# A change to a kernel

A Trainium2 kernel in Tile. Each change is traced through the code before it is run; then its result is given, and at the end why.

## The inputs

From the reference program:

~~~python
D_MODEL = 1024
BATCH = 1
SEQ = 256
DEPTH = 2
N_A_LAYERS = (DEPTH + 1) // 2
N_B_LAYERS = DEPTH - N_A_LAYERS
HEAD_DIM = 64
N_HEADS = D_MODEL // HEAD_DIM
N_KV = 4
GQA_R = N_HEADS // N_KV
KV_DIM = N_KV * HEAD_DIM
NUM_BUCKETS = 32
MAX_DISTANCE = 2048
CMP_BLOCK = 32
CMP_STRIDE = 16
CMP_HIDDEN = 256
SEL_BLOCK = 64
SEL_TOPN = 8
SEL_Q_CHUNK = 16
FORCE_BONUS = 100.0
WIN = 256
BAND_BLOCK = 128
DILATIONS = ((128, 1), (512, 4), (2048, 16))
N_DIL = len(DILATIONS)
FFN_HIDDEN = -(-8 * D_MODEL // (3 * 256)) * 256
RMS_EPS = 1e-6
NEG_INF = -1e30
A_IN_DIM = D_MODEL + 6 * KV_DIM + 3 * N_HEADS
B_Q_DIM = N_DIL * D_MODEL
SHARED_KV_DIM = N_DIL * 2 * KV_DIM
DEPTH_2 = 1
CHUNK = 64
Q_BLOCK = 128
A_HEADS = 8
A_HEAD_DIM = 64
A_WIDTH = A_HEADS * A_HEAD_DIM
IDX_HEADS = 4
IDX_DIM = 64
TOPK_MAX = 256
REL_BUCKETS = 32
REL_MAX_DIST = 128
SSM_GROUPS = 16
SSM_GROUP_CH = 16
SSM_WIDTH = SSM_GROUPS * SSM_GROUP_CH
SSM_STATE = 64
DT_MIN = 0.001
DT_MAX = 0.1
MEM_TOKENS = 256
def setup_inputs(seed=0):
    out = dict(first_inputs(seed))
    for name, value in second_inputs(seed + 1).items():
        if name != "x":
            out[name + "_2"] = value
    return out
def setup_inputs(seed=0):
    import zlib
    import numpy as np
    out = dict(_drawn_inputs(seed))
    spreads = {}
    factors = {'a_b_gate': 2.858,
     'a_pe_k': 4.849,
     'kv_norm': 2.996,
     'ffn1_norm_2': 4.311,
     'mix_norm_2': 3.569,
     'a_q_gain_2': 8.0,
     'a_k_gain_2': 8.0,
     'ssm_lambda_re_2': 64.0,
     'ssm_lambda_im_2': 27.008,
     'ssm_log_dt_2': 29.76,
     'ssm_b_re_2': 38.496,
     'ssm_b_im_2': 37.824,
     'ssm_c_re_2': 39.936,
     'ssm_c_im_2': 36.856,
     'mem_norm_2': 8.0,
     'm_q_gain_2': 8.0,
     'm_k_gain_2': 8.0,
     'ffn2_norm_2': 7.12,
     'final_norm_2': 7.801,
     'rel_bias_2': 3.456}
    for name, (base, spread) in spreads.items():
        noise = np.random.default_rng([zlib.crc32(name.encode()), seed]).standard_normal(out[name].shape)
        drawn = base * np.exp(spread * noise) if base else spread * noise
        out[name] = __import__('jax').numpy.asarray(drawn.astype(out[name].dtype))
    for name, factor in factors.items():
        out[name] = (out[name] * factor).astype(out[name].dtype)
    return out
~~~

## The kernel

This version passes the check below. Parts that the changes do not touch are left out, as marked.

~~~python
import itertools
import math
from contextlib import ExitStack
import numpy as np
import concourse.bass as bass
import concourse.tile as tile
from concourse import mybir
from concourse.bass import ds, ts
F32 = mybir.dt.float32
F32R = mybir.dt.float32r
AF = mybir.ActivationFunctionType
ALU = mybir.AluOpType
AX = mybir.AxisListType
PSUM = bass.MemoryType.PSUM
P = 128
S = 256
D = 1024
KD = D // P
FF = 2816
KF = FF // P
EPS = 1e-6
BIG = 1e30
AHEAD = 400
BEHIND = 100
GAP = 20
WARM = 16
NU = 384
GAINS = [
    "norm_mix0", "norm_ffn0", "kv_norm", "norm_mix1", "norm_ffn1", "final_norm",
    "ffn1_norm_2", "mix_norm_2", "mem_norm_2", "ffn2_norm_2", "final_norm_2",
]
def _layout():
    off, n = {}, 0
    for g in GAINS:
        off[g] = n
        n += KD
    for name, w in (
        ("pe_k0", 16), ("pe_k1", 16), ("pe_v0", 16), ("pe_v1", 16),
# ... lines 39 to 46 left out
VOFF, NVEC = _layout()
NSOON = VOFF["lam_re"]
COFF = {}
# ... lines 50 to 53 left out
NCON = _n
def _bucket_causal(d):
    if d < 16:
        return d
    k = 0
    while k < 15 and d ** 16 >= 16 ** 16 * 2 ** (7 * (k + 1)):
        k += 1
    return 16 + k
def _bucket_both(r):
    n = abs(r)
    if n < 8:
        b = n
    else:
        k = 0
        while k < 7 and n * n >= 64 * 2 ** (k + 1):
            k += 1
        b = 8 + k
    return b + (16 if r > 0 else 0)
def _shape_consts():
    con = np.zeros((P, NCON), np.float32)
# ... lines 74 to 96 left out
def blocks(t):
    return t.rearrange("p (b q) -> p b q", b=2)
def flipped(t):
    return blocks(t)[:, :, ::-1]
class Builder:
    def __init__(self, ctx, tc, A):
# ... lines 103 to 105 left out
        self.cpool = e(tc.tile_pool(name="const", bufs=1))
        self.xpool = e(tc.tile_pool(name="xres", bufs=1))
        self.pad(e(tc.tile_pool(name="pad0", bufs=1)), 192)
        self.xs_pool = e(tc.tile_pool(name="xsplit", bufs=2))
        self.pad(e(tc.tile_pool(name="pad1", bufs=1)), 320)
        self.raw = e(tc.tile_pool(name="raw", bufs=4))
        self.wsp = e(tc.tile_pool(name="wsplit", bufs=4))
        self.tmp = e(tc.tile_pool(name="tmp", bufs=2))
        self.pad(e(tc.tile_pool(name="pad2", bufs=1)), 320)
        self.mm = e(tc.tile_pool(name="mm", bufs=2, space=PSUM))
        self.sc = e(tc.tile_pool(name="sc", bufs=2, space=PSUM))
        self.tr = e(tc.tile_pool(name="tr", bufs=2, space=PSUM))
        self.ov = e(tc.tile_pool(name="ov", bufs=2, space=PSUM))
# ... lines 119 to 121 left out
        self.vec = self.cpool.tile([P, NSOON], F32, name="vec")
        self.gains = self.cpool.tile([P, KD * len(GAINS)], F32, name="gains")
        nc.scalar.dma_start(self.gains, A["vec"][:, :KD * len(GAINS)])
        self.con = self.cpool.tile([P, NCON], F32, name="con")
        self.ident = self.con[:, COFF["ident"]:COFF["ident"] + P]
        self.ones = self.cpool.tile([P, P], F32, name="ones")
        nc.vector.memset(self.ones, 1.0)
        self.mhalf = self.cpool.tile([P, 16], F32, name="mhalf")
        nc.gpsimd.memset(self.mhalf, -0.5)
        for _ in range(WARM):
            nc.tensor.matmul(self.bank("mm")[:, :P], self.ones, self.ones, start=True, stop=True)
    def rest(self):
        self.nc.sync.dma_start(self.con, self.A["con"])
        self.nc.sync.dma_start(self.vec, self.A["vec"][:, :NSOON])
    def pad(self, pool, nbytes):
        self.nc.gpsimd.memset(pool.tile([P, nbytes // 4], F32, name="pad"), 0.0)
    def n(self, s):
        self.uid += 1
        return f"{s}_{self.uid}"
    def v(self, name, w):
        o = VOFF[name]
        return self.vec[:, o:o + w] if o < NSOON else self.vec2[:, o - NSOON:o - NSOON + w]
    def load(self, w, r0, kb, c0, cols, dst=None):
        nc = self.nc
        t = self.raw.tile([P, 8 * 256], F32, tag="raw", name=self.n("raw"))
        v = t[:, :kb * cols].rearrange("p (k c) -> p k c", c=cols)
        nc.sync.dma_start(v, w[r0:r0 + kb * P, c0:c0 + cols].rearrange("(k p) c -> p k c", p=P))
        return v
    def split(self, v, kb, cols):
        nc = self.nc
        h = self.wsp.tile([P, 1024], F32R, tag="wh", name=self.n("wh"))
        l = self.wsp.tile([P, 1024], F32R, tag="wl", name=self.n("wl"))
        hv = h[:, :kb * cols].rearrange("p (k c) -> p k c", c=cols)
        lv = l[:, :kb * cols].rearrange("p (k c) -> p k c", c=cols)
        nc.scalar.activation(hv, v, AF.Copy)
        nc.vector.tensor_tensor(lv, v, hv.bitcast(F32), ALU.subtract)
        return [(hv[:, k], lv[:, k]) for k in range(kb)]
    def units(self, w, K, c0, cols=256, step=8):
        kbs = [min(8, K // P - k) for k in range(0, K // P, 8)]
        raws, r0 = [], 0
        for kb in kbs:
            raws.append((self.load(w, r0, kb, c0, cols), kb))
            r0 += kb * P
        g = P
        while 2 * g <= cols and 2 * g * kbs[0] <= 1024:
            g *= 2
        for c in range(0, cols, g):
            hl = [u for v, kb in raws for k in range(0, kb, step) for u in self.split(v[:, k:min(k + step, kb), c:c + g], min(step, kb - k), g)]
            for i in range(0, g, P):
                yield [(h[:, i:i + P], l[:, i:i + P]) for h, l in hl]
    def ahead(self, units):
        first = next(units)
        return itertools.chain([first], units)
    def wide_units(self, w, K, c0, cols):
        res = []
        n = 1024 // cols
        for k0 in range(0, K // P, 2 * n):
            kb = min(2 * n, K // P - k0)
            v = self.load(w, k0 * P, kb, c0, cols)
            for k in range(0, kb, n):
                m = min(n, kb - k)
                res += self.split(v[:, k:k + m, :], m, cols)
        return res
    def mm3(self, ps, pairs):
        nc = self.nc
        n = len(pairs)
        for i, ((sh, sl), (mh, ml)) in enumerate(pairs):
            nc.tensor.matmul(ps, sh, mh, start=(i == 0), stop=False)
            nc.tensor.matmul(ps, sh, ml, start=False, stop=False)
            nc.tensor.matmul(ps, sl, mh, start=False, stop=(i == n - 1))
    def bank(self, tag):
        return getattr(self, tag).tile([P, 512], F32, tag=tag, name=self.n(tag))
    def take(self):
        tag = "mm"
        if self.wide:
            tag = ("mm", "sc", "tr", "mm", "sc", "tr", "ov")[self.turn % 7]
            self.turn += 1
        return self.bank(tag)
    def proj(self, unit, X):
        o = self.take()[:, :S]
        self.mm3(o, list(zip(unit, X)))
        return o
    def proj_tok(self, wide, X, tb, cols):
        o = self.take()[:, :cols]
        sl = slice(tb * P, tb * P + P)
        self.mm3(o, [((xh[:, sl], xl[:, sl]), w) for (xh, xl), w in zip(X, wide)])
        return o
    def split_act(self, src, name, k, pool=None, flip=False):
        nc = self.nc
        src = flipped(src) if flip else blocks(src)
        pool, pre = (pool, name) if pool else (self.xs_pool, "x")
        h = pool.tile([P, S], F32R, tag=f"{pre}h{k}", name=self.n(name + "h"))
        l = pool.tile([P, S], F32R, tag=f"{pre}l{k}", name=self.n(name + "l"))
        h3, l3 = blocks(h), blocks(l)
        nc.scalar.activation(h3, src, AF.Copy)
        nc.vector.tensor_tensor(l3, src, h3.bitcast(F32), ALU.subtract)
        return h, l
    def gain(self, name, k):
        return self.gains[:, VOFF[name] + k:VOFF[name] + k + 1]
    def gsplit(self, x, g, k):
        nc = self.nc
        h = self.xs_pool.tile([P, S], F32R, tag=f"xh{k}", name=self.n("xh"))
        l = self.xs_pool.tile([P, S], F32R, tag=f"xl{k}", name=self.n("xl"))
        nc.scalar.activation(h, x, AF.Copy, scale=g)
        nc.vector.scalar_tensor_tensor(l, x, g, h.bitcast(F32), ALU.mult, ALU.subtract)
        return h, l
    def sq_begin(self):
        return self.tmp.tile([P, 2, S], F32, tag="sqacc", name=self.n("sqacc"), bufs=1)
    def sq_add(self, acc, x, k, scale=1.0, split=False):
        nc = self.nc
        if k == 0:
            nc.scalar.activation(acc[:, 0], x, AF.Square, scale=scale)
        elif k == KD - 1 and split:
            nc.scalar.activation(acc[:, 1], x, AF.Square, scale=scale)
        else:
            s = self.tmp.tile([P, S], F32, tag="sq", name=self.n("sq"), bufs=3)
            nc.scalar.activation(s, x, AF.Square, scale=scale)
            nc.gpsimd.tensor_tensor(acc[:, 0], acc[:, 0], s, ALU.add)
    def sq_sum(self, ps, acc, split=False):
        n = 2 if split else 1
        for tb in range(2):
            with self.tc.high_priority(offset=0 if split else -(AHEAD + GAP) * tb):
                for i in range(n):
                    self.nc.tensor.matmul(ps[:, tb:tb + 1], acc[:, i, tb * P:tb * P + P], self.ones[:, 0:1], start=(i == 0), stop=(i == n - 1))
    def rms(self, ss, gap=0):
        nc = self.nc
        res = []
        for tb in range(2):
            with self.tc.high_priority(offset=-gap * tb):
                v = self.tmp.tile([P, 1], F32, tag=f"rv{tb}", name=self.n("rv"))
                nc.vector.tensor_scalar(v, ss[:, tb:tb + 1], 1.0 / D, EPS, ALU.mult, ALU.add)
                r = self.tmp.tile([P, 1], F32, tag=f"rr{tb}", name=self.n("rr"), bufs=4)
                nc.gpsimd.tensor_tensor(r, v, self.mhalf[:, 0:1], ALU.pow)
                res.append(r)
        return res
    def rows(self, r):
        ps = self.bank("ov")[:, :S]
        for tb in range(2):
            self.row(ps, r, tb)
        return ps
    def row(self, ps, r, tb):
        self.nc.tensor.matmul(ps[:, tb * P:tb * P + P], r[tb].to_broadcast([P, P]), self.ident, start=True, stop=True)
    def rows_kept(self, r, more=0):
        R = self.tmp.tile([P, S], F32, tag="R", name=self.n("R"))
        ps = self.bank("ov")[:, :S]
        for tb in range(2):
            with self.tc.high_priority(offset=-(GAP + more) * tb):
                self.row(ps, r, tb)
                self.nc.vector.tensor_copy(R[:, tb * P:tb * P + P], ps[:, tb * P:tb * P + P])
        return R
    def rstd(self, acc, split=False):
        ps = self.bank("ov")
        self.sq_sum(ps, acc, split)
        r = self.rms(ps[:, 0:2], 0 if split else AHEAD + GAP)
        return self.rows_kept(r), r
    def norm_all(self, xs, gains, split=False):
        acc = self.sq_begin()
        X = [[] for _ in gains]
        with self.tc.high_priority(offset=AHEAD):
            for k in range(KD):
                for i, g in enumerate(gains):
                    X[i].append(self.gsplit(xs[k], self.gain(g, k), k))
            for k in range(KD):
                self.sq_add(acc, xs[k], k, split=split)
            R, r = self.rstd(acc, split)
        return X, R, r
    def norm_twice(self, pool, xs, first, second):
        nc = self.nc
        gg = pool.tile([P, KD], F32, name="gg")
        o1, o2 = VOFF[first], VOFF[second]
        nc.vector.tensor_tensor(gg, self.gains[:, o1:o1 + KD], self.gains[:, o2:o2 + KD], ALU.mult)
        acc, acc2 = self.sq_begin(), pool.tile([P, 2, S], F32, name="sqacc2")
        X = []
        with self.tc.high_priority(offset=AHEAD):
            for k in range(KD):
                X.append(self.gsplit(xs[k], gg[:, k:k + 1], k))
                self.sq_add(acc, xs[k], k)
                self.sq_add(acc2, xs[k], k, self.gain(first, k))
            ps = self.bank("ov")
            self.sq_sum(ps, acc)
            self.sq_sum(ps[:, 2:4], acc2)
            ss2 = pool.tile([P, 2], F32, name="ss2")
            nc.vector.tensor_copy(ss2, ps[:, 2:4])
            r1 = self.rms(ps[:, 0:2])
            for _ in range(2):
                for tb in range(2):
                    nc.vector.tensor_tensor(ss2[:, tb:tb + 1], ss2[:, tb:tb + 1], r1[tb], ALU.mult)
            r2 = self.rms(ss2)
            for tb in range(2):
                nc.vector.tensor_tensor(r2[tb], r2[tb], r1[tb], ALU.mult)
            R = self.rows_kept(r2, AHEAD)
        ps = self.bank("ov")[:, :S]
        for tb in range(2):
            with self.tc.high_priority(offset=-(4 + 2 * tb) * GAP):
                self.row(ps, r1, tb)
        self.scale(xs, first, ps)
        return X, R
    def ffn(self, xs, gain, w_up, w_down, factor, between=None, after=None, skew=0, split=False, end=None):
        nc, tc = self.nc, self.tc
        with tc.tile_pool(name=self.n("hid"), bufs=1) as hp:
            if skew:
                self.pad(hp, skew)
            if after:
                X, R = self.norm_twice(hp, xs, after, gain)
            else:
                (X,), R, _ = self.norm_all(xs, [gain], split)
            H = []
            self.hid = hp
            for mp in range(KF // 2):
                if mp in (2, 4) and between:
                    between(mp)
                ua = self.units(w_up, D, mp * 256)
                ub = self.units(w_up, D, FF + mp * 256)
                for c in range(2):
                    k = 2 * mp + c
                    pa = self.proj(next(ua), X)
                    pb = self.proj(next(ub), X)
                    a = hp.tile([P, S], F32, tag="fa", name=self.n("fa"), bufs=2)
                    nc.vector.tensor_tensor(a, pa, R, ALU.mult)
                    b = hp.tile([P, S], F32, tag="fb", name=self.n("fb"), bufs=2)
                    nc.vector.tensor_tensor(b, pb, R, ALU.mult)
                    nc.scalar.activation(a, a, AF.Silu)
                    nc.vector.tensor_tensor(b, a, b, ALU.mult)
                    h = hp.tile([P, S], F32R, name=self.n("hh"), tag=f"hh{k}")
                    l = hp.tile([P, S], F32R, name=self.n("hl"), tag=f"hl{k}")
                    nc.scalar.activation(h, b, AF.Copy)
                    nc.vector.tensor_tensor(l, b, h.bitcast(F32), ALU.subtract)
                    H.append((h, l))
            self.out_proj(xs, w_down, FF, H, factor)
            return end and end()
    def out_proj(self, xs, w, K, X, factor):
        nc = self.nc
        for mp in range(4):
            for c, u in enumerate(self.units(w, K, mp * 256)):
                ps = self.proj(u, X)
                m = 2 * mp + c
                nc.vector.scalar_tensor_tensor(xs[m], ps, float(factor), xs[m], ALU.mult, ALU.add)
    def bias_rows(self):
        nc, A = self.nc, self.A
        self.u1 = nc.dram_tensor("u1_scratch", (4, 16, NU), F32, kind="Internal").ap()
        self.u2 = nc.dram_tensor("u2_scratch", (8, NU), F32, kind="Internal").ap()
        with self.tc.tile_pool(name="biasb", bufs=1) as bp:
            oh = bp.tile([32, 2 * NU], F32, name="oh")
            nc.sync.dma_start(oh, A["oh"])
            um = bp.tile([16, 4 * NU], F32, name="um")
            nc.sync.dma_start(um, A["um"])
            rbt = bp.tile([32, 24], F32, name="rbt")
            nc.sync.dma_start(rbt[:, 0:16], A["rel_bias"])
            nc.sync.dma_start(rbt[:, 16:24], A["rel_bias_2"])
            ps = self.bank("tr")
            nc.tensor.matmul(ps[:16, :NU], rbt[:, 0:16], oh[:, :NU], start=True, stop=True)
            u = bp.tile([16, 4, NU], F32, name="u1")
            for s in range(4):
                nc.vector.scalar_tensor_tensor(u[:, s], ps[:16, :NU], -1.0, um[:, s * NU:(s + 1) * NU], ALU.mult, ALU.add)
            nc.scalar.dma_start(self.u1.rearrange("s h i -> h s i"), u)
            ps2 = self.bank("tr")
            nc.tensor.matmul(ps2[:8, :NU], rbt[:, 16:24], oh[:, NU:], start=True, stop=True)
            u2 = bp.tile([8, NU], F32, name="u2")
            nc.vector.tensor_scalar(u2, ps2[:8, :NU], -1.0, None, ALU.mult)
            nc.scalar.dma_start(self.u2, u2)
    def bias_tile(self, pool, u, row0, heads, tag, bufs):
        t = pool.tile([P, heads, S], F32, tag=tag, name=self.n("bt"), bufs=bufs)
        src = bass.AP(u.tensor, row0 * NU, [[1, P], [NU, heads], [1, S]])
        self.nc.sync.dma_start(t, src)
        return t
    def pv_transposed(self, pt_pool, Pm, i, width=384, bufs=4):
        nc = self.nc
        ps = self.bank("tr")
        nc.tensor.transpose(ps[:, 0:128], Pm[:, 0:128], self.ident)
        nc.tensor.transpose(ps[:, 128:256], Pm[:, 128:256], self.ident)
        nc.tensor.transpose(ps[:, 256:384], Pm[:, 256:384], self.ident)
        pt = pt_pool.tile([P, width], F32, tag="pt", name=self.n("pt"), bufs=bufs)[:, :384]
        if i % 4 == 3:
            nc.vector.tensor_copy(pt, ps[:, :384])
        else:
            nc.scalar.activation(pt, ps[:, :384], AF.Copy)
        return pt
    def pv_mm(self, O, i, V, pt, start, stop):
        nc = self.nc
        o = O[64 * i:64 * i + 64]
        nc.tensor.matmul(o[:, 0:256], V[0], pt[:, 0:256], start=start, stop=False, skip_group_check=True)
        nc.tensor.matmul(o[:, 128:256], V[1], pt[:, 256:384], start=False, stop=stop, skip_group_check=True)
    def pv_pair(self, O, V, pts, start, stop):
        nc = self.nc
        for kb, (q0, q1, c0) in enumerate(((0, 256, 0), (128, 256, 256))):
            for i, pt in enumerate(pts):
                nc.tensor.matmul(O[64 * i:64 * i + 64, q0:q1], V[kb], pt[:, c0:c0 + q1 - q0], start=(start and kb == 0), stop=(stop and kb == 1), skip_group_check=True)
    def evac_k(self, dst, ps, R):
        self.nc.vector.tensor_tensor(dst, ps, R, ALU.mult)
    def key_parts(self, pool, ps, R, dst):
        nc = self.nc
        t = pool.tile([P, S], F32, tag="kt", name=self.n("kt"), bufs=2)
        nc.vector.tensor_tensor(t, ps, R, ALU.mult)
        t = blocks(t)
        for gp in range(2):
            h, o = slice(64 * gp, 64 * gp + 64), slice(64 - 64 * gp, 128 - 64 * gp)
            H, L = dst(gp)
            nc.scalar.activation(H[h], t[h], AF.Copy)
            nc.vector.tensor_tensor(L[h], t[h], H[h].bitcast(F32), ALU.subtract)
            nc.scalar.activation(H[o], t[h], AF.Copy)
            nc.gpsimd.tensor_tensor(L[o], t[h], H[h].bitcast(F32), ALU.subtract)
    def query_parts(self, pool, ps, Rn, tags):
        nc = self.nc
        t = pool.tile([P, S], F32, tag="kt", name=self.n("qt"), bufs=2)
        nc.vector.tensor_tensor(flipped(t), blocks(ps), blocks(Rn), ALU.mult)
        res = []
        for i, tag in enumerate(tags):
            h, o = slice(64 * i, 64 * i + 64), slice(64 - 64 * i, 128 - 64 * i)
            q = pool.tile([P, S], F32R, name=self.n("q"), tag=tag, bufs=1)
            nc.scalar.activation(q[h], t[h], AF.Copy)
            nc.vector.tensor_tensor(q[o], t[h], q[h].bitcast(F32), ALU.subtract)
            res.append(q)
        return res
    def nsa(self, xs, first):
        nc, tc, A = self.nc, self.tc, self.A
        w = A["a_w_in"]
        ukc = itertools.chain(*first)
        (X,), R, r = self.norm_all(xs, ["norm_mix0"], True)
        with tc.high_priority(offset=-BEHIND):
            self.bias_rows()
        with ExitStack() as es:
            ap = es.enter_context(tc.tile_pool(name="nsa", bufs=1))
            Rn = ap.tile([P, S], F32, name="Rn")
            nc.scalar.activation(Rn, R, AF.Copy, scale=-0.125)
            KH = [ap.tile([P, 2, 2, P], F32R, name=f"KH{g}") for g in range(4)]
            KL = [ap.tile([P, 2, 2, P], F32R, name=f"KL{g}") for g in range(4)]
            Kc = ap.tile([P, 4, 32], F32, name="Kcmp")
            nc.gpsimd.memset(Kc, 0.0)
            Vc = ap.tile([P, 4, 4, 64], F32, name="Vc")
            Vs = ap.tile([P, 2, 2, S], F32, name="Vsw")
            G = ap.tile([P, 2, 48], F32, name="gates")
            Gv = G.rearrange("p t (h b) -> p t h b", b=3)
            cm = self.con[:, COFF["cmask"]:COFF["cmask"] + 64].rearrange("p (t n) -> p t n", t=2)
            zos = [ap.tile([P, 2, 4, 32], F32, name=f"zo{i}") for i in range(2)]
            for zo in zos:
                nc.gpsimd.memset(zo, 0.0)
            cp = es.enter_context(tc.tile_pool(name="cmp", bufs=1))
            QP = {g: [] for g in range(4)}
            uq = {}
            def queries(k):
                g, j = divmod(k, 2)
                if j == 0:
                    uq[g] = self.units(w, D, g * 256)
                QP[g] += self.query_parts(ap, self.proj(next(uq[g]), X), Rn, [f"q{g % 2}_{2 * j + i}" for i in range(2)])
            def keys(br, units):
                for mt, u in enumerate(units):
                    self.key_parts(ap, self.proj(u, X), R, lambda gp: (KH[2 * mt + gp][:, :, br], KL[2 * mt + gp][:, :, br]))
            blks, kcs = [], []
            def windows(wi, units):
                nm = "kv"[wi]
                if wi == 0:
                    kcs.append(cp.tile([P, 2, 2, S], F32, name="kcv", tag="kcv"))
                kc = kcs[0][:, wi]
                for mt, u in enumerate(units):
                    self.evac_k(kc[:, mt, :], self.proj(u, X), R)
                blk = cp.tile([P, 16, 60], F32, name="blk" + nm)
                blks.append(blk)
                for gp in range(2):
                    for j2 in range(2):
                        pe = self.v(f"pe_{nm}{j2}", 16)[64 * gp:64 * gp + 64]
                        for half in range(2):
                            src = kc[64 * gp:64 * gp + 64, :, 16 * half:16 * half + 240]
                            src = src.rearrange("p m (n c j) -> p j c m n", c=8, j=2)[:, j2]
                            dst = blk[64 * j2:64 * j2 + 64, 8 * half:8 * half + 8, 30 * gp:30 * gp + 30]
                            dst = dst.rearrange("p c (m n) -> p c m n", m=2)
                            pb = pe[:, 8 * half:8 * half + 8].unsqueeze(2).unsqueeze(3).to_broadcast([64, 8, 2, 15])
                            (nc.vector if half else nc.gpsimd).tensor_tensor(dst, src, pb, ALU.add)
# ... lines 489 to 502 left out
            def hidden(hb, half):
                w1 = [self.load(A["a_w1_" + nm], 1024 * half, 8, 0, 256) for nm in ("k", "v")]
                for c in range(8 * half, 8 * half + 8):
                    for i in range(2):
                        nc.tensor.matmul(hb[64 * i:64 * i + 60, :256], blks[i][:, c, :], w1[i][:, c % 8, :], start=(c == 0), stop=(c == 15), skip_group_check=True)
            def compression(hb):
                h1 = cp.tile([P, 256], F32, name="h1")
# ... lines 510 to 516 left out
                for nm in ("k", "v"):
                    w2[nm] = cp.tile([P, 2, 2, 64], F32, name="w2" + nm)
# ... lines 519 to 521 left out
                h1t = cp.tile([P, 2, 60], F32, name="h1t")
# ... lines 523 to 527 left out
                h1r = cp.tile([P, 2, 4, 4, 32], F32, name="h1r", tag="kcv")
# ... lines 529 to 544 left out
            O = []
            def begin(g):
                st = {"T": self.bias_tile(ap, self.u1, g * 4, 4, "T", 2), "P": {}}
                for nm in ("mst", "den"):
                    st[nm] = ap.tile([P, 4, 2, 2], F32, name=self.n(nm), tag=nm, bufs=2)
                return st
            def scores(g, st, j):
                T, mst, den = st["T"], st["mst"], st["den"]
                for hh in (2 * j, 2 * j + 1):
# ... lines 554 to 559 left out
                    for br in range(2):
                        z = ap.tile([P, 384], F32, name=self.n("z"), tag="z", bufs=12)
# ... lines 562 to 570 left out
            def compressed(g, st):
                T = st["T"]
                zc = ap.tile([P, 2, 4, 15], F32, name=self.n("zc"), tag="zc", bufs=2)
                nc.gpsimd.memset(zc[:, 0, :, 7:15], BIG)
                zo = zos[g % 2]
                bk = self.bank("ov")
                ps, zt = bk[:, 0:S], bk[:, S:2 * S]
                for hh in range(4):
                    nc.tensor.matmul(ps[32 * hh:32 * hh + 32], Kc[:, g], QP[g][hh].bitcast(F32), start=True, stop=True, tile_position=(0, 32 * hh))
                sc = ap.tile([P, S], F32, name=self.n("pc"), tag="pc", bufs=2)
# ... lines 581 to 586 left out
                mc = ap.tile([P, 2, 4], F32, name=self.n("mc"), tag="mc", bufs=2)
                nc.vector.tensor_reduce(mc, zc, AX.X, ALU.min)
                nc.gpsimd.tensor_tensor(zc, mc.unsqueeze(3).to_broadcast([P, 2, 4, 15]), zc, ALU.subtract)
                nc.scalar.activation(zc, zc, AF.Exp)
                nc.gpsimd.tensor_tensor(zc, zc, cm[:, :, 0:15].unsqueeze(2).to_broadcast([P, 2, 4, 15]), ALU.mult)
                nc.vector.tensor_reduce(mc, zc, AX.X, ALU.add)
                nc.vector.tensor_scalar(mc, mc, 1e-30, None, ALU.max)
                nc.vector.reciprocal(mc, mc)
                nc.vector.tensor_tensor(mc, mc, Gv[:, :, 4 * g:4 * g + 4, 0], ALU.mult)
                nc.gpsimd.tensor_tensor(zo[:, :, :, 0:15], zc, mc.unsqueeze(3).to_broadcast([P, 2, 4, 15]), ALU.mult)
                for qb in range(2):
                    nc.tensor.transpose(ps[:, qb * P:qb * P + P], zo[:, qb].rearrange("p h n -> p (h n)"), self.ident)
                pc = ap.tile([P, S], F32, name=self.n("pc"), tag="pc", bufs=2)
                nc.vector.tensor_copy(pc, ps)
                st["pc"] = pc
            def values(g, st, j):
                den = st["den"][:, 2 * j:2 * j + 2]
                nc.vector.reciprocal(den, den)
                nc.vector.tensor_tensor(den, den, Gv[:, :, 4 * g + 2 * j:4 * g + 2 * j + 2, 1:3].rearrange("p t h b -> p h b t"), ALU.mult)
                Op = self.bank("ov")[:, :S]
                ptss = []
                for br in range(2):
                    pts = []
                    for i in range(2):
                        z = st["P"][2 * j + i, br]
                        nc.vector.tensor_scalar(z[:, 0:128], z[:, 0:128], den[:, i, br, 0:1], None, ALU.mult)
                        nc.vector.tensor_scalar(z[:, 128:384], z[:, 128:384], den[:, i, br, 1:2], None, ALU.mult)
                        pts.append(self.pv_transposed(ap, z, br + 2 * i))
                    ptss.append(pts)
                for br in range(2):
                    self.pv_pair(Op, [Vs[:, br, tb, 64 * g:64 * g + 64] for tb in range(2)], ptss[br], br == 0, False)
                nc.tensor.matmul(Op, Vc[:, g, 2 * j:2 * j + 2, :].rearrange("p i d -> p (i d)"), st["pc"], start=False, stop=True, skip_group_check=True)
                O.append(self.split_act(Op, "o", 2 * g + j, flip=True))
            windows(0, ukc)
            windows(1, self.units(w, D, 1280))
            keys(0, self.units(w, D, 1536))
            queries(0)
            keys(1, self.units(w, D, 2048))
            self.wide = False
            st = [begin(0)]
            hb = self.bank("ov")
            values_in(1)
            scores(0, st[0], 0)
# ... lines 630 to 637 left out
            for k in range(8):
                g, j = divmod(k, 2)
                if k > 1:
                    if j == 0:
                        st.append(begin(g))
                    scores(g, st[g], j)
                if 1 < k < 7:
                    queries(k + 1)
                if k > 1 and j == 0:
                    compressed(g, st[g])
                if k:
# ... lines 649 to 652 left out
    def dilated(self, xs):
        nc, tc, A = self.nc, self.tc, self.A
        (XK, XQ), R, r = self.norm_all(xs, ["kv_norm", "norm_mix1"])
        with tc.tile_pool(name="dil", bufs=1) as ap:
            Rn = ap.tile([P, S], F32, name="Rn1")
            nc.scalar.activation(Rn, R, AF.Copy, scale=-0.125)
            KH = [[ap.tile([P, S], F32R, name=f"KH{d}{g}") for g in range(4)] for d in range(3)]
            KL = [[ap.tile([P, S], F32R, name=f"KL{d}{g}") for g in range(4)] for d in range(3)]
            V = ap.tile([P, 3, 2, S], F32, name="Vd")
            Q, O, Z = {}, [], {}
            def queries(g, d):
                for j, u in enumerate(self.units(A["b_w_q"], D, d * D + g * 256)):
                    for i, q in enumerate(self.query_parts(ap, self.proj(u, XQ), Rn, [f"q{g % 2}_{d}_{2 * j + i}" for i in range(2)])):
                        Q[d, 4 * g + 2 * j + i] = q
            T = {}
            def scores(h):
# ... lines 669 to 672 left out
                mst = ap.tile([P, 3, 2], F32, name=self.n("mst"), tag="mst", bufs=4)
                den = ap.tile([P, 2, 3], F32, name=self.n("den"), tag="den", bufs=4)
                rden = ap.tile([P, 2], F32, name=self.n("rden"), tag="rden", bufs=4)
                zs = []
                for d in range(3):
                    z = ap.tile([P, 384], F32, name=self.n("z"), tag="z", bufs=8)
# ... lines 679 to 696 left out
            def values(p):
# ... lines 698 to 700 left out
                def turned(d):
                    return [self.pv_transposed(ap, z[d], 0, bufs=6) for z in (z0, z1)]
# ... lines 703 to 709 left out
                Rd = ap.tile([P, S], F32, name=self.n("Rd"), tag="kt", bufs=2)
                nc.scalar.activation(Rd, ps, AF.Copy)
                o = ap.tile([P, S], F32, name=self.n("od"), tag="kt", bufs=2)
# ... lines 713 to 733 left out
    def final(self, xs, gain):
        nc = self.nc
        acc = self.sq_begin()
        pool = self.hid
        res = [pool.tile([P, S], F32, name=f"res{k}") for k in range(KD)]
        Rs = pool.tile([P, S], F32, name="Rs")
        v = pool.tile([P, 2], F32, name="fv")
        r = pool.tile([P, 2], F32, name="fr")
        with self.tc.high_priority(offset=AHEAD):
# ... lines 743 to 749 left out
            R = self.rows([r[:, 0:1], r[:, 1:2]])
# ... lines 751 to 755 left out
        return [(k, res[k]) for k in (*range(2, KD), 0, 1)]
    def scale(self, xs, gain, R):
        for k in range(KD):
            self.nc.vector.scalar_tensor_tensor(xs[k], xs[k], self.gain(gain, k), R, ALU.mult, ALU.mult)
    def exp_exact(self, pool, dst, x, n, tag):
        nc = self.nc
        xc = pool.tile([P, n], F32, name=self.n("ex"), tag=tag + "x")
        kf = pool.tile([P, n], F32, name=self.n("ek"), tag=tag + "k")
        p = pool.tile([P, n], F32, name=self.n("ep"), tag=tag + "p")
        bits = pool.tile([P, n], mybir.dt.int32, name=self.n("eb"), tag=tag + "b")
# ... lines 766 to 775 left out
    def s5_consts(self, pool):
        nc = self.nc
        t = {}
        def new(nm):
            t[nm] = pool.tile([P, 8], F32, name="s5" + nm)
            return t[nm]
        lr, li = self.v("lam_re", 8), self.v("lam_im", 8)
        V = nc.vector
# ... lines 784 to 818 left out
    def s5_prepare(self, keep):
        nc, tc = self.nc, self.tc
        V, G = nc.vector, nc.gpsimd
        self.rot = nc.dram_tensor("rot_scratch", (8, P, 2, S), F32, kind="Internal").ap()
        self.bt = nc.dram_tensor("bt_scratch", (2, 2, P, 512), F32, kind="Internal").ap()
        self.s5_mag = keep.tile([P, 8], F32, name="s5mag")
        self.s5_zc = keep.tile([P, 8, 3, 32], F32, name="s5zc")
        G.memset(self.s5_zc, 0.0)
        def vw(nm, a):
            return self.v(nm, 128)[:, 64 * a:64 * a + 64].rearrange("p (s c) -> p s c", c=16)
        with tc.tile_pool(name="s5pre", bufs=1) as pool:
            def new(nm, shape):
                return pool.tile(shape, F32, name=self.n(nm), tag=nm)
# ... lines 832 to 838 left out
            for a in range(2):
                sl = slice(4 * a, 4 * a + 4)
                Z = new("Z", [P, 2, 640])
# ... lines 842 to 858 left out
                CS = new("CS", [P, 4, 2, S])
# ... lines 860 to 867 left out
                L = 1
# ... lines 869 to 885 left out
    def s5(self, pool, ypool, us):
        nc = self.nc
        V, G = nc.vector, nc.gpsimd
        Y = []
        for a in range(2):
            BT = pool.tile([P, 2, 512], F32, name=self.n("BT"), tag="BT", bufs=1)
# ... lines 892 to 894 left out
            for b in range(4):
                s = 4 * a + b
                def new(nm):
                    return pool.tile([P, 2, S], F32, name=self.n(nm), tag=nm, bufs=2)
                CS = new("CSr")
# ... lines 900 to 920 left out
            y = pool.tile([P, S], F32, name=self.n("y"), tag="y", bufs=1)
# ... lines 922 to 926 left out
    def mem_norm(self, keep, mp):
        nc = self.nc
        if mp == 4:
            Rm, self.rm = self.rstd(self.accm)
            self.Rm = keep.tile([P, S], F32, name="Rm")
            nc.scalar.activation(self.Rm, Rm, AF.Copy)
            return
        acc = self.accm = keep.tile([P, 2, S], F32, name="accm")
        self.XM = []
        for k in range(KD):
            m = keep.tile([P, S], F32, name=self.n("mem"), tag="mem", bufs=2)
# ... lines 938 to 940 left out
    def mem_project(self, keep):
        nc, A = self.nc, self.A
        self.mk = []
        for i, u in enumerate(self.units(A["w_mem_kv_2"], D, 0)):
            x = keep.tile([P, S], F32, name=f"mk{i}", tag="mem", bufs=2)
            nc.vector.tensor_tensor(x, self.proj(u, self.XM), self.Rm, ALU.mult)
            self.mk.append(x)
        wv = self.wide_units(A["w_mem_kv_2"], D, 256, 256)
        self.MV = keep.tile([P, 2, S], F32, name="MV")
        for tb in range(2):
            ps = self.proj_tok(wv, self.XM, tb, 256)
            nc.vector.tensor_scalar(self.MV[:, tb, :], ps, self.rm[tb], None, ALU.mult)
    def mem_keys(self, keep):
        nc = self.nc
        self.KM = KM = keep.tile([P, 2, 2, S], F32, name="KM")
# ... lines 956 to 966 left out
    def head_ss(self, ps, col, x):
        nc = self.nc
        sq = self.tmp.tile([P, S], F32, tag="sq", name=self.n("sq"), bufs=3)
        nc.scalar.activation(sq, x, AF.Square)
        bo = self.con[:, COFF["bones"]:COFF["bones"] + 2]
        for tb in range(2):
            nc.tensor.matmul(ps[:, tb * 16 + col:tb * 16 + col + 2], sq[:, tb * P:tb * P + P], bo, start=True, stop=True)
    def head_rstd(self, pool, ps, n):
        nc = self.nc
        v = pool.tile([P, 2, n], F32, name=self.n("hv"), tag="hv", bufs=2)
        nc.vector.tensor_scalar(v, ps[:, 0:32].rearrange("p (t c) -> p t c", t=2)[:, :, :n], 1.0 / 64, EPS, ALU.mult, ALU.add)
        r = pool.tile([P, 2, n], F32, name=self.n("hr"), tag="hr", bufs=2)
        nc.gpsimd.tensor_tensor(r, v, self.mhalf[:, 0:1].unsqueeze(2).to_broadcast([P, 2, n]), ALU.pow)
        return r
    def head_rows(self, pool, r, col):
        nc = self.nc
        ps = self.bank("tr")
        for tb in range(2):
            b = pool.tile([P, 2, 64], F32, name=self.n("hb"), tag="hb", bufs=2)
            nc.vector.tensor_copy(b, r[:, tb, col:col + 2].unsqueeze(2).to_broadcast([P, 2, 64]))
            nc.tensor.matmul(ps[:, tb * P:tb * P + P], b.rearrange("p i d -> p (i d)"), self.ident, start=True, stop=True)
        return ps[:, :S]
    def mixer(self, xs):
        nc, tc, A = self.nc, self.tc, self.A
        V, G = nc.vector, nc.gpsimd
        w = A["w_in_2"]
        (X,), R, _ = self.norm_all(xs, ["mix_norm_2"])
        with ExitStack() as es:
            mp = es.enter_context(tc.tile_pool(name="mix", bufs=1))
            def new(nm, shape, pool=mp):
                return pool.tile(shape, F32, name=self.n(nm), tag=nm)
            def evac(nm, u, pool=mp, view=blocks):
                x = new(nm, [P, S], pool)
                V.tensor_tensor(view(x), blocks(self.proj(u, X)), blocks(R), ALU.mult)
                return x
            s5 = ExitStack()
            sp = s5.enter_context(tc.tile_pool(name="s5", bufs=1))
# ... lines 1004 to 1007 left out
            KI = new("KI", [P, 2, S])
# ... lines 1009 to 1012 left out
            wf = self.tmp.tile([P, S], F32, tag="sq", name="wf", bufs=3)
# ... lines 1014 to 1019 left out
            VA = new("VA", [P, 2, 64])
# ... lines 1021 to 1035 left out
            KA = new("KA", [P, 2, S])
# ... lines 1037 to 1052 left out
            KM, MV = self.KM, self.MV
            with s5:
                Y = self.s5(sp, mp, us)
            def gate(j):
                for c in range(2 * j, 2 * j + 2):
                    for u in self.units(w, D, 1476 + c * 256):
                        gt = mp.tile([P, S], F32, name=self.n("sg"), tag="sg", bufs=24)
                        V.tensor_tensor(gt, self.proj(u, X), R, ALU.mult)
                        nc.scalar.activation(gt, gt, AF.Tanh, scale=0.5)
                        yield gt
# ... lines 1063 to 1065 left out
            ap = es.enter_context(tc.tile_pool(name="att2", bufs=1))
            OA, OM = [], []
            for p in range(2):
                Op = self.bank("ov")[:, :S]
                st = ap.tile([P, 2, 2, 2], F32, name=self.n("stm"), tag="stm", bufs=2)
                zs = [ap.tile([P, 512], F32, name=self.n("zm"), tag="z", bufs=4) for _ in range(2)]
# ... lines 1072 to 1079 left out
                for i in range(2):
# ... lines 1081 to 1087 left out
                    pt = ap.tile([P, 512], F32, tag="pt", name=self.n("ptm"), bufs=4)
# ... lines 1089 to 1095 left out
            pen = ap.tile([P, 384], F32, name="pen")
            sco = ap.tile([P, 384], F32, name="sco")
# ... lines 1098 to 1100 left out
            for qb in range(2):
                nk = 128 * (qb + 1)
                s_ = sco[:, 128 * qb:128 * qb + nk]
                for p in range(2):
                    ps = self.bank("sc")
                    nc.tensor.matmul(ps[:, :2 * nk], qi[p][:, qb * P:qb * P + P], KI[:, :, 0:nk], start=True, stop=True)
                    rel = ap.tile([P, 512], F32, name=self.n("rel"), tag="rel", bufs=2)
# ... lines 1108 to 1110 left out
                m8 = ap.tile([P, 8], F32, name=self.n("m8"), tag="m8", bufs=2)
# ... lines 1112 to 1115 left out
            for p in range(4):
                Op = self.bank("ov")[:, :S]
                st = ap.tile([P, 2, 4], F32, name=self.n("st"), tag="st", bufs=3)
                zs = [ap.tile([P, 512], F32, name=self.n("z"), tag="z", bufs=4) for _ in range(2)]
                T2 = self.bias_tile(ap, self.u2, 2 * p, 2, "T2", 2)
                bp = ap.tile([P, 2, 384], F32, name=self.n("bp"), tag="bp", bufs=1)
# ... lines 1122 to 1133 left out
                for i in range(2):
                    z = zs[i]
                    V.tensor_scalar(z[:, 0:128], z[:, 0:128], st[:, 1, 2 * i:2 * i + 1], None, ALU.mult)
                    V.tensor_scalar(z[:, 128:384], z[:, 128:384], st[:, 1, 2 * i + 1:2 * i + 2], None, ALU.mult)
                    pts.append(self.pv_transposed(ap, z, i, 512))
                self.pv_pair(Op, [VA[:, tb, :] for tb in range(2)], pts, True, True)
                OA.append(self.split_act(Op, "oa", p, flip=True))
            G0 = [gt for j in range(2) for gt in gate(j)]
            M = []
            for m4 in range(0, KD, 4):
                uga = self.units(A["w_glu_2"], 256, m4 * P, 512)
                ugb = self.units(A["w_glu_2"], 256, D + m4 * P, 512)
                for gt in G1[m4:m4 + 4]:
                    pb = self.proj(next(ugb), Y)
                    sb = mp.tile([P, S], F32, name=self.n("sb"), tag="sb", bufs=2)
                    nc.scalar.activation(sb, pb, AF.Tanh, scale=0.5)
                    pa = self.proj(next(uga), Y)
                    V.scalar_tensor_tensor(sb, sb, 1.0, pa, ALU.add, ALU.mult)
                    G.tensor_tensor(gt, gt, sb, ALU.mult)
                    M.append(gt)
            for m4 in range(0, KD, 4):
                uo = self.units(A["w_o_m_2"], 256, m4 * P, 512)
                for i, gt in enumerate(G2[m4:m4 + 4]):
                    V.scalar_tensor_tensor(gt, gt, 1.0, self.proj(next(uo), OM), ALU.add, ALU.mult)
                    G.tensor_tensor(M[m4 + i], M[m4 + i], gt, ALU.add)
            MX = []
            for m4 in range(0, KD, 4):
                for i, u in enumerate(self.units(A["w_o_a_2"], 512, m4 * P, 512)):
                    m, gt = m4 + i, G0[m4 + i]
                    V.scalar_tensor_tensor(gt, gt, 1.0, self.proj(u, OA), ALU.add, ALU.mult)
                    G.tensor_tensor(M[m], M[m], gt, ALU.add)
                    MX.append(self.split_act(M[m], "mg", m))
            self.wide = True
            self.out_proj(xs, A["w_out_2"], D, MX, 0.5)
STAGES = ["nsa", "ffn0", "dil", "ffn1", "fin1", "ffn1_2", "mix", "ffn2_2", "fin2"]
def body(tc, A, out, stages=None):
    stages = stages or STAGES
    with ExitStack() as ctx:
        b = Builder(ctx, tc, A)
        nc = b.nc
        xs, first = [], []
        for k in range(KD):
            x = b.xpool.tile([P, S], F32, name=f"x{k}")
            (nc.scalar if k % 2 else nc.sync).dma_start(x, A["xT"][k * P:(k + 1) * P, :])
            xs.append(x)
            if k % 4 == 3 and "nsa" in stages:
                first.append(b.ahead(b.units(A["a_w_in"], D, 1024 + P * (k // 4), P, 4)))
        b.rest()
        if "nsa" not in stages:
            b.bias_rows()
        late = None
        for s in stages:
            if s in ("ffn1", "fin1", "ffn1_2", "mix") and late is None:
                late = ctx.enter_context(tc.tile_pool(name="late", bufs=1))
            if s == "nsa":
                b.nsa(xs, first)
            elif s == "ffn0":
                b.ffn(xs, "norm_ffn0", A["ffn_w_up0"], A["ffn_w_down0"], 1.0)
            elif s == "dil":
                b.dilated(xs)
            elif s == "ffn1":
                b.ffn(xs, "norm_ffn1", A["ffn_w_up1"], A["ffn_w_down1"], 1.0, lambda mp: b.mem_norm(late, mp), skew=352)
            elif s == "fin1" and "ffn1_2" not in stages:
                b.final(xs, "final_norm")
            elif s == "ffn1_2":
                def between(mp):
                    if mp == 2:
                        b.mem_project(late)
                        return
                    b.vec2 = b.hid.tile([P, 640], F32, name="vec2")[:, :NVEC - NSOON]
                    nc.sync.dma_start(b.vec2, A["vec"][:, NSOON:])
                    b.mem_keys(late)
                    b.s5_prepare(late)
                b.ffn(xs, "ffn1_norm_2", A["ffn1_w_in_2"], A["ffn1_w_out_2"], 0.5, between, "final_norm" if "fin1" in stages else None, skew=288)
            elif s == "mix":
                b.mixer(xs)
            elif s == "ffn2_2":
                def end():
                    order = b.final(xs, "final_norm_2")
                    for i, (k, x) in enumerate(order):
                        (nc.scalar if i % 2 else nc.sync).dma_start(out[k * P:(k + 1) * P, :], x)
                b.ffn(xs, "ffn2_norm_2", A["ffn2_w_in_2"], A["ffn2_w_out_2"], 0.5, skew=352, split=True, end=end)
            elif s == "fin2":
                pass
def _pack(I):
    f = np.float32
    def cols(v):
        return np.ascontiguousarray(np.asarray(v, f).reshape(-1, P).T)
    A = {}
    vec = np.zeros((P, NVEC), f)
    def put(name, a):
        vec[:, VOFF[name]:VOFF[name] + a.shape[1]] = a
    src = {
        "norm_mix0": I["norm_mix"][0], "norm_mix1": I["norm_mix"][1],
        "norm_ffn0": I["norm_ffn"][0], "norm_ffn1": I["norm_ffn"][1],
        "kv_norm": I["kv_norm"], "final_norm": I["final_norm"],
# ... lines 1230 to 1248 left out
    def states(a):
        return np.ascontiguousarray(np.asarray(a, f).reshape(8, P, 16).transpose(1, 0, 2).reshape(P, 128))
# ... lines 1251 to 1268 left out
def kernel(**inputs):
# ... lines 1270 to 1274 left out
    for name, a in arrays.items():
        A[name] = nc.dram_tensor(f"in_{name}_dram", a.shape, mybir.dt.from_np(a.dtype), kind="ExternalInput").ap()
        feed[f"in_{name}_dram"] = a
    out = nc.dram_tensor("out_0_dram", (D, S), F32, kind="ExternalOutput").ap()
# ... lines 1279 to 1283 left out
~~~

## The check

Each version is built for the chip and then run in the instruction-level simulator with its race detector on. The run must end, and the outputs must be finite and agree with the reference within bounds. A version can fail by a data race, a semaphore race, a deadlock, NaN or inf, wrong values, a read of memory that it has not written, or a refusal by the build. The simulator fills memory that was never written with NaN and refuses most reads of bytes that still belong to an earlier tile. Tile gives a tile its slot at its first write; tiles of one tag take their slots in the order in which the code first writes them, while other ready work may be reordered; a deadlock over slots is found when the kernel is built. The race detector takes semaphore waits and drains, with what follows from them, as order. Queue order serves between TensorE's matmuls and transposes, except in the row-tile case below; on another engine it does not order a compute instruction's write after an earlier compute instruction's read, whatever the distance. It also counts as data races, when nothing orders them, two engines on one PSUM bank and 32-partition quadrant, reads included; two matmuls from different row tiles of one tiling mode into one bank and quadrant; and two Pool instructions in which different Q7 cores both read or both write the same 16 partitions, the cores being counted from each operand's start partition. A wait on an engine's compute instruction covers its earlier compute instructions. Most reads of SBUF or PSUM bytes last written under another tensor's name are refused, padding included.

## Change 1, to the kernel above

~~~diff
--- before.py
+++ after.py
@@ -21,7 +21,7 @@
 EPS = 1e-6
 BIG = 1e30
 AHEAD = 400
-BEHIND = 100
+BEHIND = 400
 GAP = 20
 WARM = 16
 NU = 384
@@ -261,11 +261,11 @@
         return ps
     def row(self, ps, r, tb):
         self.nc.tensor.matmul(ps[:, tb * P:tb * P + P], r[tb].to_broadcast([P, P]), self.ident, start=True, stop=True)
-    def rows_kept(self, r, more=0):
+    def rows_kept(self, r):
         R = self.tmp.tile([P, S], F32, tag="R", name=self.n("R"))
         ps = self.bank("ov")[:, :S]
         for tb in range(2):
-            with self.tc.high_priority(offset=-(GAP + more) * tb):
+            with self.tc.high_priority(offset=-GAP * tb):
                 self.row(ps, r, tb)
                 self.nc.vector.tensor_copy(R[:, tb * P:tb * P + P], ps[:, tb * P:tb * P + P])
         return R
@@ -274,15 +274,19 @@
         self.sq_sum(ps, acc, split)
         r = self.rms(ps[:, 0:2], 0 if split else AHEAD + GAP)
         return self.rows_kept(r), r
-    def norm_all(self, xs, gains, split=False):
+    def norm_all(self, xs, gains, split=False, wait=False):
         acc = self.sq_begin()
         X = [[] for _ in gains]
         with self.tc.high_priority(offset=AHEAD):
             for k in range(KD):
                 for i, g in enumerate(gains):
                     X[i].append(self.gsplit(xs[k], self.gain(g, k), k))
+            scale = 1.0
+            if wait:
+                scale = self.tmp.tile([P, 1], F32, name="one_late")
+                self.nc.vector.tensor_scalar(scale, X[0][-1][1].bitcast(F32)[:, 0:1], 1.0, 1.0, ALU.max, ALU.min)
             for k in range(KD):
-                self.sq_add(acc, xs[k], k, split=split)
+                self.sq_add(acc, xs[k], k, scale, split)
             R, r = self.rstd(acc, split)
         return X, R, r
     def norm_twice(self, pool, xs, first, second):
@@ -309,22 +313,28 @@
             r2 = self.rms(ss2)
             for tb in range(2):
                 nc.vector.tensor_tensor(r2[tb], r2[tb], r1[tb], ALU.mult)
-            R = self.rows_kept(r2, AHEAD)
-        ps = self.bank("ov")[:, :S]
-        for tb in range(2):
-            with self.tc.high_priority(offset=-(4 + 2 * tb) * GAP):
-                self.row(ps, r1, tb)
-        self.scale(xs, first, ps)
-        return X, R
+        R = self.tmp.tile([P, S], F32, tag="R", name=self.n("R"))
+        ps, R1 = self.bank("ov")[:, :S], pool.tile([P, S], F32, name="R1")
+        def spread(tb):
+            self.row(ps, r2, tb)
+            nc.vector.tensor_copy(R[:, tb * P:tb * P + P], ps[:, tb * P:tb * P + P])
+        def norm(tb):
+            bk = self.take()
+            self.row(bk, r1, tb)
+            nc.vector.tensor_copy(R1[:, tb * P:tb * P + P], bk[:, tb * P:tb * P + P])
+            if tb == 1:
+                self.scale(xs, first, R1)
+        return X, R, [spread, spread, norm, norm]
     def ffn(self, xs, gain, w_up, w_down, factor, between=None, after=None, skew=0, split=False, end=None):
         nc, tc = self.nc, self.tc
         with tc.tile_pool(name=self.n("hid"), bufs=1) as hp:
             if skew:
                 self.pad(hp, skew)
             if after:
-                X, R = self.norm_twice(hp, xs, after, gain)
+                X, R, steps = self.norm_twice(hp, xs, after, gain)
             else:
                 (X,), R, _ = self.norm_all(xs, [gain], split)
+                steps = []
             H = []
             self.hid = hp
             for mp in range(KF // 2):
@@ -332,10 +342,22 @@
                     between(mp)
                 ua = self.units(w_up, D, mp * 256)
                 ub = self.units(w_up, D, FF + mp * 256)
+                prods = []
                 for c in range(2):
                     k = 2 * mp + c
-                    pa = self.proj(next(ua), X)
-                    pb = self.proj(next(ub), X)
+                    if steps and mp < 3:
+                        if c == 0:
+                            prods = [self.proj(next(ua), X), self.proj(next(ub), X)]
+                            if mp < 2:
+                                steps[2 * mp](0)
+                            prods.append(self.proj(next(ua), X))
+                            if mp != 1:
+                                steps[mp + 1](1)
+                            prods.append(self.proj(next(ub), X))
+                        pa, pb = prods[2 * c:2 * c + 2]
+                    else:
+                        pa = self.proj(next(ua), X)
+                        pb = self.proj(next(ub), X)
                     a = hp.tile([P, S], F32, tag="fa", name=self.n("fa"), bufs=2)
                     nc.vector.tensor_tensor(a, pa, R, ALU.mult)
                     b = hp.tile([P, S], F32, tag="fb", name=self.n("fb"), bufs=2)
@@ -436,7 +458,9 @@
         nc, tc, A = self.nc, self.tc, self.A
         w = A["a_w_in"]
         ukc = itertools.chain(*first)
-        (X,), R, r = self.norm_all(xs, ["norm_mix0"], True)
+        uv = itertools.chain(*[self.ahead(self.units(w, D, 1280 + P * i, P)) for i in range(2)])
+        self.rest()
+        (X,), R, r = self.norm_all(xs, ["norm_mix0"], True, True)
         with tc.high_priority(offset=-BEHIND):
             self.bias_rows()
         with ExitStack() as es:
@@ -618,7 +642,7 @@
                 nc.tensor.matmul(Op, Vc[:, g, 2 * j:2 * j + 2, :].rearrange("p i d -> p (i d)"), st["pc"], start=False, stop=True, skip_group_check=True)
                 O.append(self.split_act(Op, "o", 2 * g + j, flip=True))
             windows(0, ukc)
-            windows(1, self.units(w, D, 1280))
+            windows(1, uv)
             keys(0, self.units(w, D, 1536))
             queries(0)
             keys(1, self.units(w, D, 2048))
@@ -1178,8 +1202,8 @@
             xs.append(x)
             if k % 4 == 3 and "nsa" in stages:
                 first.append(b.ahead(b.units(A["a_w_in"], D, 1024 + P * (k // 4), P, 4)))
-        b.rest()
         if "nsa" not in stages:
+            b.rest()
             b.bias_rows()
         late = None
         for s in stages:
~~~

### Trace

1. Hunks in order.
 - `BEHIND` goes from 100 to 400, which is the priority offset of `bias_rows` (pool `biasb`, two `tr` banks).
 - `rows_kept` loses `more` (tag `R`, one `ov` bank).
 - `norm_all` gains `wait`: a `[P,1]` tile `one_late` in `tmp`, used as the scale of `sq_add`.
 - `norm_twice` returns closures. `R` stays in `tmp`, a new `R1` (`[P,S]`, 1 KiB) goes in `hid`, and `ps` is an `ov` bank.
 - `ffn` collects four products for mp 0 to 2 and calls the closures between them.
 - `nsa` builds `uv` early and calls `rest()` there; `windows(1, uv)` consumes it.
 - `body` calls `rest()` only without "nsa".

2. `BEHIND`. Can the lower priority close a cycle? `bias_rows` reads only its own DMAs (`oh`, `um`, `rbt`) and takes two `tr` banks. The third `take()` in `nsa` is also `tr` if `turn` starts at 0, and it is first written after those two. The `nsa` pool may wait for `biasb` space. Both waits run towards `bias_rows`, which needs nothing from the projections or from `nsa` tiles, so there is no cycle.

3. `more` removed. The printed callers are `rstd`, with `rows_kept(r)`, and `norm_twice`, whose call is gone. No printed caller passes a second argument.

4. `one_late`. The source is `X[0][-1][1]`, the low part `l` of k = 7, written by `gsplit` just above. max(x, 1) then min(.., 1) gives exactly 1.0 for finite x, so the squares are unchanged.
 - Legality: VectorE reads one SBUF column and writes SBUF. ScalarE takes a `[P,1]` pointer scale, as the Trainium skill states for ACTIVATE, and `norm_twice` already gives Square a `[P,1]` gain.
 - The tile is passed without a slice. `self.rm[tb]` is likewise a whole tile passed as a scalar, to `tensor_scalar`.
 - Arguments: `sq_add(acc, xs[k], k, scale, split)` matches the signature. k = 0 writes `acc[:,0]`, k = 3 adds through `sq` on Pool, and k = 7 with split writes `acc[:,1]`. Both halves are written before `sq_sum` reads them.
 - The DVE write to ACT read is a tracked tile dependency.

5. `uv` and weight slots. `first` makes two raw tiles. With step 4 and 128 columns each gives two splits, so four `wh`/`wl` pairs fill the four slots. `uv` makes raws 3 and 4, which fit in bufs=4. With step 8 and g = 128, each is one split of 8*128 = 1024 columns, so pairs 5 and 6 are wanted.
 - Question: pair 5 is written in code before the projection that frees pair 1. Does it hang?
 - Pair 1 is freed by the first projection in `windows(0, ukc)`. Those matmuls need pairs 1 and 2, X from `gsplit`, and an `mm` bank.
 - X lives under `xh{k}`/`xl{k}`, and `gsplit` does not read `wh`. `norm_all` and `bias_rows` write no `wh`, and neither does `windows(0)`, its units having been drawn already.
 - So nothing that frees pairs 1 and 2 follows pair 5 in its own tag or depends on it. Other ready ACT and PE work passes the blocked split.
 - Raw 5, in `keys(0)`, needs raw 1, freed once its two splits are done. The chain ends.

6. Values of `uv`. Columns 1280 to 1407, then 1408 to 1535, K = 1024. The old call yielded the same two 128-column units, and `windows` enumerates mt = 0, 1. The same data arrives in the same order.

7. `rest()` moved. Who reads `con` or `vec` before it? Between the old place and the new one stand only loads and splits. `ident` is first read in `rows_kept` inside `norm_all`, after `self.rest()` in code, and `v("pe_..")` comes later. Gains have their own DMA in `__init__`. The path without "nsa" still calls it. Every printed reader follows the write.

8. Closures, by hand.
 - mp 0: ua0, ub0, `steps[0](0)` = spread(0), ua1, `steps[1](1)` = spread(1), ub1.
 - mp 1: two products, `steps[2](0)` = norm(0), two products.
 - mp 2: `between(2)`, two products, one, `steps[3](1)` = norm(1), one.
 - mp 3 to 10: the old branch.
 - `prods[2*c:2*c+2]` gives (ua0, ub0), then (ua1, ub1), which is right. `R` is fully written by spread(0) and spread(1) before the first `tensor_tensor(a, pa, R, ...)` in code.

9. Banks in mp 0. Four products stay open until `R` exists. The wide rotation is mm, sc, tr, mm, sc, tr, ov; any four consecutive takes use at most two of one tag, each with bufs=2.
 - `ov`: the sums bank, the spread bank and perhaps one product. The sums bank is last read by the `ss2` copy and `rms(ps[:, 0:2])`. Both precede `r2`, so it is free before spread(0) writes.
 - If `wide` were false (the line setting it after `nsa` is left out), ua1 would wait in `mm` for ua0's evacuation. That needs spread(1), which uses `ov` and not ua1, so still no cycle.
 - mp 1 takes five including `bk`; five consecutive in the rotation also use at most two of a tag.

10. Spread and norm in PSUM. spread(1) writes columns 128 to 255 of the bank while DVE copies 0 to 127. The PSUM rule forbids two engines in one bank and quadrant together, and Tile orders same-bank pairs within a tensor. Each half has start and stop, and the Trainium skill's PSUM page says `first_mm` clears bits and not data, so half 0 survives.
 - norm(0) writes and reads `bk[:, 0:128]`, norm(1) `bk[:, 128:256]`. No unwritten half of `bk` is read.

11. `R1` and `xs`. `R1` is complete after norm(1), and then `scale(xs, first, R1)` reads it. All its operands are SBUF tensors starting at partition 0. `xs` must be scaled before `out_proj`, which comes after mp 10. `between(2)` runs `mem_project`, which uses `XM`, `Rm` and `rm`, not `xs`. The earlier `gsplit` and `sq_add` reads are ordered by tile tracking.

12. Lifetimes. `r1` and `r2` are tag `rr{tb}`, bufs=4, with `rm` still alive until mp 2. In code order that is rm, r1, r2; the next `rr` is in `mixer`, after the last read of r1. Tag `R` keeps one new tile here. Weight units are drawn ua0, ub0, ua1, ub1 as before, each consumed by its own projection, so `wh` and `raw` order is unchanged.

13. Space: `R1` adds 1 KiB in `hid`, with `late` and `s5pre` beside it, and `one_late` a few dozen bytes. The shapes in `s5pre` and the widths of `con` and `vec` are partly left out, so no total can be formed.

14. Weighing. No fault follows from the printed lines. The riskiest access is the fifth `wh` write from `uv`, requested before its slot's freeing matmuls in code. It closes because the projections in `windows(0, ukc)` need nothing from `uv`. The remaining doubt is unseen space and the scheduler's handling of that blocked split. The forecast is a pass.

Verdict before the run: it passes the check (chance of passing: 83 in 100).

### Result

The version passed the check.

## Why change 1 passed

A near version read memory that it had not written, or went out of bounds:

~~~text
RuntimeError: Attempt to read data for sbuf tensor con_103 (id: 11) accessed memory that's uninitialized
~~~

From that version to this one (the hunks that bear on the fault; 8 others are left out):

~~~diff
--- before.py
+++ after.py
@@ -443,4 +459,6 @@
         w = A["a_w_in"]
         ukc = itertools.chain(*first)
+        uv = itertools.chain(*[self.ahead(self.units(w, D, 1280 + P * i, P)) for i in range(2)])
+        self.rest()
         (X,), R, r = self.norm_all(xs, ["norm_mix0"], True, True)
         with tc.high_priority(offset=-BEHIND):
@@ -624,6 +642,4 @@
                 nc.tensor.matmul(Op, Vc[:, g, 2 * j:2 * j + 2, :].rearrange("p i d -> p (i d)"), st["pc"], start=False, stop=True, skip_group_check=True)
                 O.append(self.split_act(Op, "o", 2 * g + j, flip=True))
-            uv = itertools.chain(*[self.ahead(self.units(w, D, 1280 + P * i, P)) for i in range(2)])
-            self.rest()
             windows(0, ukc)
             windows(1, uv)
~~~

The change moves the load of `con`, and that is where it could most easily have broken. `rest()` holds the only printed write, `self.nc.sync.dma_start(self.con, self.A["con"])`. Its first printed reader is indirect: `norm_all` calls `rstd`, which calls `rows_kept` and then `row`, whose matmul takes `self.ident`, a slice of `con`. In the passing version `self.rest()` stands in `nsa` just before `norm_all(xs, ["norm_mix0"], True, True)`, so Tile records the matmul's read as depending on that DMA.

The near version put `self.rest()` after `norm_all`, just ahead of `windows(0, ukc)`. The identity matmul was then recorded before any write, so no dependency could hold it back. The message names `con_103` as uninitialized but not the reading instruction; that matmul is the likely one. The rule comes from the code and the message: the write must precede its first reader in code order, whatever priority either has.

The weight slots hold too. `uv` asks for a fifth `wh`/`wl` pair when `first` already fills four, and the projections in `windows(0, ukc)` that free them need nothing from `uv`.

On a chip. No chip run of this version is shown, and a pass in the simulator leaves that open.

The trace in hindsight. The forecast was right. Step 7 decided it: it found `ident` first read in `rows_kept`, inside `norm_all`, after `self.rest()`, which is the order the near version broke. The last step ranked the fifth `wh` write as the riskiest access, while the near run shows the moved load to be a proven danger. The pass settles, for the build, the doubts about slots in step 5, banks in step 9 and space in step 13. Step 9 rested partly on the left-out line that sets `wide`, step 2 on the unprinted start of `turn`, and step 13 on left-out sizes.

To carry over. When a change moves the load of a constant tile, follow helper calls to its first reader, including aliases such as an identity slice, and check that the load comes earlier in code. For weights drawn early, check that what frees the older slots needs nothing from the new draw.
